# A change to a kernel

A Trainium2 kernel in raw Bass. Each change is traced through the code before it is run; then its result is given, and at the end why.

## The inputs

From the reference program:

~~~python
D_MODEL = 1024
BATCH = 1
SEQ = 512
DEPTH = 1
CHUNK = 64
N_META = 16
Q_BLOCK = 128
EPS = 1e-6
GLA_HEADS = 4
GLA_DK = 64
GLA_DV = 128
GLA_GATE_RANK = 16
GLA_TAU = 16.0
GLA_QK = GLA_HEADS * GLA_DK
GLA_VW = GLA_HEADS * GLA_DV
MLA_HEADS = 4
MLA_Q_RANK = 256
MLA_KV_RANK = 128
MLA_NOPE = 128
MLA_ROPE = 64
MLA_V = 128
MLA_OUT = MLA_HEADS * MLA_V
ROPE_BASE = 10000.0
D_MIX = GLA_VW + MLA_OUT
IN_WIDTHS = (GLA_QK, GLA_QK, GLA_VW, GLA_VW, GLA_GATE_RANK, MLA_Q_RANK, MLA_KV_RANK, MLA_ROPE)
D_IN = sum(IN_WIDTHS)
N_GROUPS = 8
EXPERTS_PER_GROUP = 8
N_EXPERTS = N_GROUPS * EXPERTS_PER_GROUP
TOP_K = 2
D_EXPERT = 512
MOE_BLOCK = 128
HG_HEADS = 8
HG_DK = 64
HG_DV = 64
HG_WIDTH = HG_HEADS * HG_DK
CONV_WIDTH = 512
CONV_K = 3
N_BRANCH = 2
PEER_HEADS = 8
PEER_NKEYS = 128
PEER_N = PEER_NKEYS * PEER_NKEYS
PEER_QDIM = 256
PEER_HALF = PEER_QDIM // 2
PEER_TOPK = 16
PEER_BLOCK = 128
IN_SPLITS = [HG_WIDTH] * 4 + [CONV_WIDTH] * 3 + [N_BRANCH * D_MODEL]
def setup_inputs(seed=0):
    out = dict(first_inputs(seed))
    for name, value in second_inputs(seed + 1).items():
        if name != "x":
            out[name + "_2"] = value
    return out
def setup_inputs(seed=0):
    import zlib
    import numpy as np
    out = dict(_drawn_inputs(seed))
    spreads = {}
    factors = {'mla_q_norm': 4.65,
     'mla_kv_norm': 3.791,
     'router_group_b': 11.61,
     'router_expert_b': 12.656,
     'hg_lb_logits_2': 4.142,
     'hg_out_norm_g_2': 12.171,
     'norm_final_g_2': 23.859,
     'gla_b_a': 3.236,
     'gla_out_norm': 6.238,
     'ffn_norm': 3.574,
     'norm_ffn_g_2': 10.805}
    for name, (base, spread) in spreads.items():
        noise = np.random.default_rng([zlib.crc32(name.encode()), seed]).standard_normal(out[name].shape)
        drawn = base * np.exp(spread * noise) if base else spread * noise
        out[name] = __import__('jax').numpy.asarray(drawn.astype(out[name].dtype))
    for name, factor in factors.items():
        out[name] = (out[name] * factor).astype(out[name].dtype)
    return out
~~~

## The kernel

This version passes the check below. Parts that the changes do not touch are left out, as marked.

~~~python
import math
from contextlib import ExitStack
import numpy as np
import concourse.bass as bass
from concourse import mybir
F32 = mybir.dt.float32
U32 = mybir.dt.uint32
I32 = mybir.dt.int32
ACT = mybir.ActivationFunctionType
ALU = mybir.AluOpType
AX = mybir.AxisListType
P = 128
D = 1024
KD = D // P
# ... lines 15 to 17 left out
NT = SEQ // P
# ... lines 19 to 21 left out
HT = SEQ // 2
FIRST, SECOND = slice(META, META + HT), slice(META + HT, L)
# ... lines 24 to 37 left out
KH = HG_W // P
PEER_H, NKEYS, TOPK = 8, 128, 16
RING = 10
# ... lines 41 to 44 left out
    at = 0
# ... lines 46 to 54 left out
        self.engine, self.sem, self.n = engine, sem, 0
# ... lines 56 to 59 left out
class Core:
    def __init__(self, nc, stack):
        self.nc, self.stack = nc, stack
        self.psum = stack.enter_context(nc.psum_tensor("psum", [P, 8, 512], F32))
        self.sems = []
    def sem(self, name):
        self.sems.append(self.nc.alloc_semaphore(name=name))
        return self.sems[-1]
    def lasting(self, name):
        return self.nc.alloc_semaphore(name="lasting_" + name)
# ... lines 70 to 73 left out
    def sb(self, name, shape, dt=F32):
        return self.stack.enter_context(self.nc.sbuf_tensor("sb_" + name, shape, dt))
# ... lines 76 to 79 left out
        self.core, self.name = core, name
# ... lines 81 to 85 left out
    def sb(self, name, shape, dt=F32):
        return self.stack.enter_context(self.core.nc.sbuf_tensor(f"{self.name}_{name}", shape, dt))
    def sem(self, name):
        return self.core.sem(f"{self.name}_{name}")
# ... lines 90 to 93 left out
        self.rows = core.sb("rows", [P, KD, 512])
# ... lines 95 to 108 left out
    core.h = core.sb("h", [P, KD, L])
    core.y = core.sb("y", [P, KD, SEQ])
    core.ones = core.sb("ones", [P, P])
    core.ident = core.sb("ident", [P, P])
    core.vec = core.sb("vec", [P, VEC_W])
    core.m3 = core.sb("m3", [P, SEQ])
FIRST_TILES = (11, 0, 1, 2, 3, 10, 8, 9, 4, 5, 6, 7)
FIRST_JOBS = ("T11", "T0", "T1", "T2", "T3", "V4", "V0", "V1", "V2", "V3", "MU", "T10", "T8", "T9", "T4", "T5",
# ... lines 117 to 121 left out
def first_mixer(core, A, y):
    nc, ps, vec, ident = core.nc, core.psum, core.vec, core.ident
    PAIRS, NC, HALF = 2, SEQ // CHUNK, L // 2
# ... lines 125 to 161 left out
        p_ps, mx, ex, pn, t_ps, t_out, pv_ps, pv_out = (
            st.sem(n) for n in ("psc", "mx", "ex", "pn", "tp", "to", "pvp", "pvo"))
        w_tile, w_ready, w_used, turns = core.w.tiles, core.w.ready, core.w.summed, core.w.turns
        core.w.turns += len(FIRST_TILES) // U
        at = {name: n for n, name in enumerate(FIRST_JOBS)}
# ... lines 167 to 576 left out
                        dve.scalar_tensor_tensor(out=xn[:, k, c], in0=h[:, k, c], scalar=vec[:, VEC["mix"]][:, k:k + 1],
                                                 in1=n_rs[:, c], op0=ALU.mult, op1=ALU.mult).then_inc(xn_ready, 1)
# ... lines 579 to 683 left out
                def normalize(n):
                    dve.wait_ge(ex, n + 1)
                    step(dve.reciprocal(stat[:, 3, n:n + 1], stat[:, 2, n:n + 1]))
                    c = keys_of(n)
                    dve.tensor_scalar(prob[:, n % 3, 0:c], prob[:, n % 3, 0:c], stat[:, 3, n:n + 1], None, ALU.mult).then_inc(pn, 1)
# ... lines 689 to 694 left out
def route(core, A, y, wr, landed, gathered, T_rows, gates, block_tok, spill):
    nc, ps, ident, h = core.nc, core.psum, core.ident, core.h
    NS = SPILL + 1
# ... lines 698 to 704 left out
        rows = core.w.rows[:].rearrange("p (i b) c -> p i (b c)", b=2)
# ... lines 706 to 717 left out
        ex = st.sb("ex", [P, NS + 1])
# ... lines 719 to 724 left out
        pick, both = room(0, [2, NT, N_EXPERTS]), room(512, [NT, N_EXPERTS])
# ... lines 726 to 954 left out
def experts(core, A, wr, landed, gathered, got, work, T_rows, Y_rows, block_tok, spill):
    nc, ps, ident = core.nc, core.psum, core.ident
    F, RING, PAIRS = D_EXPERT, MOE_RING, N_EXPERTS // 2
# ... lines 958 to 970 left out
        used = [st.sem(n) for n in ("gate", "up", "down")]
# ... lines 972 to 1015 left out
        def result_out(act, u, n, wait):
            act.wait_ge(used[DOWN], n + 1)
            act.wait_ge(stored[u], wait)
            for b in range(2):
                act.activation(yo[:, u, b * 512:(b + 1) * 512], ps[:, 6 + b], ACT.Copy).then_inc(yo_ready, 1)
# ... lines 1021 to 1143 left out
    nc, ps, ident, vec, h, xn = core.nc, core.psum, core.ident, core.vec, core.h, core.y
# ... lines 1145 to 1153 left out
        (weighed, mixed, t_ps, added, squared, gains_ready, summed, plain, inv4, root4) = (
            st.sem(n) for n in ("weighed", "mixed", "tps", "added", "sq", "gains", "sum", "plain", "inv4", "root4"))
# ... lines 1156 to 1205 left out
                def add(i):
                    dve.wait_ge(t_ps, i + 1)
                    dve.tensor_tensor(tile(h, i), tile(h, i), ps[:, 2 * i:2 * i + 2].rearrange("p b (k c) -> p (b k) c", c=P),
                                      ALU.add).then_inc(added, 1)
# ... lines 1210 to 1262 left out
    conv = [A["w_in2b"][part * KH + p] for p in range(KH) for part in (1, 2, 0)]
# ... lines 1264 to 1271 left out
def second_mixer(core, A, ya1, halo):
    nc, ps, vec, ident = core.nc, core.psum, core.vec, core.ident
    NC, NL = SEQ // CHUNK, len(LEVELS) + 1
    with core.stage("mix2") as st:
# ... lines 1276 to 1286 left out
        ga = st.sb("ga", [P, KD, SEQ])
        eb, kd = ga[:, 0:KH], ga[:, KH:KD]
        F = st.sb("F", [P, 2, KH, SEQ])
        Q, K = st.sb("Q", [P, 2, KH, SEQ]), st.sb("K", [P, 2, KH, SEQ])
# ... lines 1291 to 1309 left out
        FQG, GA, CONV, GB, BR, OUT = 0, 12, 20, 32, 40, 48
# ... lines 1311 to 1314 left out
        with nc.Block() as block:
# ... lines 1316 to 1330 left out
            def _(pe):
                def product(n):
                    pe.wait_ge(w_ready[n % U], 16 * (turns + n // U + 1))
                    turn = bank_turn(n)
# ... lines 1335 to 1355 left out
                def updates():
                    pe.wait_ge(kt_out, NT)
                    pe.wait_ge(copied, 2 * KH + NT)
                    for j in range(NC - 1):
                        i, r = j // 2, slice(CHUNK * (j % 2), CHUNK * (j % 2) + CHUNK)
                        for hd in range(HG_H):
                            c = slice(HG_D * hd, HG_D * hd + HG_D)
                            o = slice(HG_D * (hd % 2), HG_D * (hd % 2) + HG_D)
                            at = (j // 2 % 2) * 256 + (hd // 2) * HG_D
                            last = nc.tensor.matmul(ps[o, 2 * (j % 2) + j // 4, at:at + HG_D], kdt[r, i, c], v[r, i, c], start=True, stop=True)
                    last.then_inc(u_ps, 1)
                def level(n, tiles=range(NT)):
# ... lines 1368 to 1372 left out
                    for i in tiles:
# ... lines 1374 to 1377 left out
                        for hd in range(HG_H):
                            r = slice(64 * (hd % 2), 64 * (hd % 2) + 64)
                            kk = K[r, n % 2, hd // 2, c] if n < NL - 1 else k[r, hd // 2, c]
# ... lines 1381 to 1384 left out
                def outputs():
                    pe.wait_ge(s_out, 2 * NL * NT)
                    for p in range(KH):
                        for i in range(NT):
                            for half in range(2):
# ... lines 1390 to 1393 left out
                                for j in (2 * i, 2 * i + 1):
                                    last = nc.tensor.matmul(ps[r, p, j * CHUNK:(j + 1) * CHUNK], state[r, p, j],
                                                            qe[r, p, j * CHUNK:(j + 1) * CHUNK], start=False, stop=j % 2 == 1,
                                                            skip_group_check=True)
                        last.then_inc(o_ps, 1)
                def sums(p):
# ... lines 1400 to 1584 left out
            def _(dve):
# ... lines 1586 to 1646 left out
                for j in range(NC - 1):
                    at = (j // 2 % 2) * 256
# ... lines 1649 to 1689 left out
                for m in range(KD):
# ... lines 1691 to 1693 left out
                    dve.tensor_scalar(xn[:, m, 0:HT], core.h[:, m, FIRST], vec[:, VEC["ffn2"]][:, m:m + 1], None, ALU.mult).then_inc(raw, 1)
# ... lines 1695 to 1697 left out
                dve.sem_inc(next_inv, 1)
# ... lines 1699 to 1701 left out
QUERIES = 2 * PEER_H
# ... lines 1703 to 1722 stand in the diff
    if name == "query":
        return A["w_query"][m % QUERIES]
# ... lines 1725 to 1729 left out
def peer(core, A, late, halo, out):
    nc, ps, ident, h = core.nc, core.psum, core.ident, core.h
    hn = core.y
# ... lines 1733 to 1741 stand in the diff
        q = st.sb("q", [P, 2, HT])
        near = st.sb("near", [P, H, 2, 2 * NKEYS])
# ... lines 1744 to 1748 left out
        square = st.sb("square", [P, 2, K * K])
        cand, cand2, hit = square[:, 0], square[:, 1], square[:].rearrange("p s (a b) -> p s a b", b=K)
# ... lines 1751 to 1762 stand in the diff
        hr = core.w.rows[:].rearrange("p (i b) c -> p i (b c)", b=2)
# ... lines 1764 to 1794 stand in the diff
                def result_out(i):
                    sp.wait_ge(done, i + 1)
# ... lines 1797 to 1812 stand in the diff
                    sp.dma_start(out[NT - 1][:, 512 * c:512 * (c + 1)], res[:, 512 * c:512 * (c + 1)]).then_inc(saved, 16)
                sp.wait_ge(saved, 16 * NT + 16)
            @block.gpsimd
            def _(pool):
                for n in range(NT * PICKS):
                    g, slot = n // K, n % RING
                    i, j = tile_of(g), head_of(g) * K + n % K
# ... lines 1820 to 1826 stand in the diff
            @block.tensor
            def _(pe):
# ... lines 1829 to 1832 left out
                def query(m):
# ... lines 1834 to 1837 left out
                    if m == QUERIES:
                        pe.wait_ge(hn_ready, 1)
                    for k in range(KD):
# ... lines 1841 to 1873 stand in the diff
                                         start=k % 4 == 0, stop=False, skip_group_check=True)
# ... lines 1875 to 1914 left out
                def late_sum():
                    pe.wait_ge(added, KD)
                    pe.wait_ge(late_sq, KD)
# ... lines 1918 to 1945 stand in the diff
                            late_sum()
                        elif name == "conv":
# ... lines 1948 to 1950 left out
                        elif m < OUT:
                            branches(m - BR)
# ... lines 1953 to 1971 stand in the diff
                    n = place_of["query", 2 * r + 1]
# ... lines 1973 to 1975 left out
                    act.activation(q[:].rearrange("p s c -> p (s c)"), ps[:, 4], ACT.Copy).then_inc(q_out, 1)
# ... lines 1977 to 1983 stand in the diff
                    act.wait_ge(w_used[n % U], turns + n // U + 1)
                    if x >= 3:
                        act.wait_ge(conv_done, x // 3)
                    act.activation(conv_c, ps[:, 6, 0:HT], ACT.Copy).then_inc(conv_copied, 1)
                def gate_out(m):
                    n = place_of["late", m]
                    act.wait_ge(w_used[n % U], turns + n // U + 1)
                    act.activation(ga[:, m] if m < KD else gb[:, m - KD], ps[:, 6 + m % 2, 0:HT], ACT.Copy).then_inc(gated, 1)
                def sigmoids(n):
                    act.wait_ge(gated, KD * (n + 1))
                    t, ready = ((ga, sig_a), (gb[:], sig_b))[n]
                    act.activation(t, t, ACT.Sigmoid).then_inc(ready, 1)
# ... lines 1996 to 2022 stand in the diff
                    if i >= 1:
                        act.wait_ge(saved, 16 * i)
                    act.activation(res.rearrange("p (b c) -> p b c", b=2),
                                   ps[:, BANK[i]:BANK[i] + 2], ACT.Square, accum_out=stat[:, i, 0:1]).then_inc(squared, 1)
                    act.wait_ge(meaned, i + 1)
                    act.activation(stat[:, i, 3:4], stat[:, i, 2:3], ACT.Sqrt).then_inc(rooted, 1)
                def last_gelu(x):
# ... lines 2030 to 2042 stand in the diff
                    act.wait_ge(saved, 16 * i)
                    for c in range(2):
                        act.wait_ge(half_sum, c + 1)
                        act.activation(res[:, 512 * c:512 * (c + 1)], ps[:, BANK[i] + c], ACT.Square,
                                       accum_out=tail[:, c:c + 1]).then_inc(half_squared, 1)
# ... lines 2048 to 2090 stand in the diff
                last_squares()
            @block.vector
            def _(dve):
                step = Chain(dve, own)
                dve.tensor_tensor(hn[:, :, 0:HT], hn[:, :, 0:HT], first_rs.unsqueeze(1).to_broadcast([P, KD, HT]), ALU.mult).then_inc(scaled, 1)
# ... lines 2096 to 2107 left out
                def experts_found(g):
# ... lines 2109 to 2113 left out
                    dve.sem_inc(e_in, 1)
                def picks_found(g):
                    i, h = tile_of(g), head_of(g)
                    step(dve.tensor_copy(idf[:], idx[:]))
                    step(dve.tensor_scalar(part[:, 0], pos[:], 4, None, ALU.logical_shift_right))
# ... lines 2119 to 2156 stand in the diff
                    dve.wait_ge(half_squared, 1)
# ... lines 2158 to 2162 left out
                    dve.sem_inc(meaned, 1)
                    dve.wait_ge(rooted, i + 1)
                    for c in range(2):
                        dve.scalar_tensor_tensor(out=res[:, 512 * c:512 * (c + 1)], in0=ps[:, BANK[i] + c],
                                                 scalar=stat[:, i, 3:4], in1=gain[:, 512 * c:512 * (c + 1)],
                                                 op0=ALU.mult, op1=ALU.mult).then_inc(done, 1)
# ... lines 2169 to 2177 stand in the diff
                    step(dve.tensor_scalar(stat[:, i, 1:2], stat[:, i, 0:1], 1.0 / D, EPS, ALU.mult, ALU.add))
                    step(dve.reciprocal(stat[:, i, 2:3], stat[:, i, 1:2]))
                    dve.sem_inc(meaned, 1)
                    dve.wait_ge(rooted, i + 1)
                    for c in range(2):
                        last = dve.scalar_tensor_tensor(out=res[:, 512 * c:512 * (c + 1)], in0=ps[:, BANK[i] + c],
                                                        scalar=stat[:, i, 3:4], in1=gain[:, 512 * c:512 * (c + 1)],
                                                        op0=ALU.mult, op1=ALU.mult)
                    step(last)
                    dve.sem_inc(done, 1)
                def convolved(p):
                    n, w = place_of["conv", 3 * p + 2], core.vec[:, VEC["conv"]]
                    dve.wait_ge(conv_copied, p + 1)
                    dve.wait_ge(w_used[n % U], turns + n // U + 1)
                    dve.tensor_copy(cc[:, 0:2], halo[:, p])
                    step(dve.tensor_tensor(cc[:, 2:], conv_c, ps[:, 7, 0:HT], ALU.mult))
                    step(dve.tensor_scalar(yb1[:, p], cc[:, 2:], w[:, 2 * KH + p:2 * KH + p + 1], None, ALU.mult))
                    for back in (1, 2):
                        tap = (2 - back) * KH + p
                        step(dve.scalar_tensor_tensor(out=yb1[:, p], in0=cc[:, 2 - back:2 - back + HT], scalar=w[:, tap:tap + 1], in1=yb1[:, p],
                                                      op0=ALU.mult, op1=ALU.add))
                    dve.tensor_tensor(yb1[:, p], yb1[:, p], ps[:, 7, HT:], ALU.mult).then_inc(conv_done, 1)
                def merge(m):
                    n = place_of["late", BR + m]
                    if m == 0:
                        dve.wait_ge(sig_a, 1)
                        dve.wait_ge(sig_b, 1)
                    dve.wait_ge(w_used[n % U], turns + n // U + 1)
                    dve.tensor_tensor(ga[:, m], ga[:, m], ps[:, 6 + m % 2, 0:HT], ALU.mult)
                    step(dve.tensor_tensor(gb[:, m], gb[:, m], ps[:, 6 + m % 2, HT:], ALU.mult))
                    dve.tensor_tensor(ga[:, m], ga[:, m], gb[:, m], ALU.add).then_inc(merged, 1)
                def add(m):
                    n = place_of["late", OUT + m]
                    dve.wait_ge(w_used[n % U], turns + n // U + 1)
                    dve.tensor_tensor(h[:, m, SECOND], h[:, m, SECOND], ps[:, 6 + m % 2, 0:HT], ALU.add).then_inc(added, 1)
                def normalize():
                    dve.wait_ge(late_ss, 1)
                    step(dve.tensor_scalar(mean, ps[:, 6, 0:HT], 1.0 / D, EPS, ALU.mult, ALU.add))
                    step(dve.reciprocal(mean, mean))
                    dve.sem_inc(late_inv, 1)
                def normalized():
# ... lines 2219 to 2223 left out
                    dve.sem_inc(hn_ready, 1)
                for g in range(2):
# ... lines 2226 to 2254 stand in the diff
        core = Core(nc, stack)
        core.w = Weights(core)
# ... lines 2257 to 2259 left out
        with core.stage("second") as st:
            late = st.sb("late", [P, 2, KH, HT])
# ... lines 2262 to 2272 left out
def constants():
# ... lines 2274 to 2293 left out
    c["reset_main"] = np.broadcast_to(starts[MAIN], (P, SEQ))
# ... lines 2295 to 2300 stand in the diff
    order = np.zeros(P, np.float32)
    for slot in range(P):
# ... lines 2303 to 2365 left out
~~~

## The check

Each version is built for the chip and then run in the instruction-level simulator with its race detector on. The run must end, and the outputs must be finite and agree with the reference within bounds. A version can fail by a data race, a semaphore race, a deadlock, NaN or inf, wrong values, a read of memory that it has not written, or a refusal by the build. The simulator fills memory that was never written with NaN and refuses most reads of bytes that still belong to an earlier tile. The race detector takes semaphore waits and drains, with what follows from them, as order. Queue order serves between TensorE's matmuls and transposes, except in the row-tile case below; on another engine it does not order a compute instruction's write after an earlier compute instruction's read, whatever the distance. It also counts as data races, when nothing orders them, two engines on one PSUM bank and 32-partition quadrant, reads included; two matmuls from different row tiles of one tiling mode into one bank and quadrant; and two Pool instructions in which different Q7 cores both read or both write the same 16 partitions, the cores being counted from each operand's start partition. A wait on an engine's compute instruction covers its earlier compute instructions. Most reads of SBUF or PSUM bytes last written under another tensor's name are refused, padding included.

## Change 1, to the kernel above

~~~diff
--- before.py
+++ after.py
@@ -1703,20 +1703,24 @@
 GA, GB, BR, OUT = (KD * n for n in range(4))
 LATE = 4 * KD
 JOBS_AT = {}
+FAN, PART = 4, 32
+BATCH = FAN
+BATCHES = NT * PEER_H * TOPK // BATCH
+PER = TOPK // BATCH
 def _jobs():
-    for g in range(10):
-        JOBS_AT.setdefault(8 * g, []).append(("query", 6 + g))
-        if g % 2:
-            JOBS_AT.setdefault(8 * g + 4, []).append(("scores", 3 + g // 2))
+    for r in range(3, PEER_H):
+        JOBS_AT.setdefault(PER * (r - 3), []).append(("query", 2 * r))
+        JOBS_AT.setdefault(PER * (r - 3) + 1, []).append(("query", 2 * r + 1))
+        JOBS_AT.setdefault(PER * (r - 3) + 2, []).append(("scores", r))
     for j in range(3 * KH + LATE):
-        JOBS_AT.setdefault(4 + 7 * j // 4, []).append(("conv", j) if j < 3 * KH else ("late", j - 3 * KH))
-    JOBS_AT.setdefault(82, []).append(("late_sum", 0))
+        JOBS_AT.setdefault(2 + 7 * j // 8, []).append(("conv", j) if j < 3 * KH else ("late", j - 3 * KH))
+    JOBS_AT.setdefault(41, []).append(("late_sum", 0))
     for h in range(PEER_H):
-        JOBS_AT.setdefault(92 + 16 * h, []).append(("query", QUERIES + 2 * h))
-        JOBS_AT.setdefault(96 + 16 * h, []).append(("query", QUERIES + 2 * h + 1))
-        JOBS_AT.setdefault(100 + 16 * h, []).append(("scores", PEER_H + h))
-    for b, job in ((90, ("rows", 2)), (94, ("rows", 3)), (98, ("residual", 2)), (128, ("residual", 3))):
-        JOBS_AT.setdefault(b, []).append(job)
+        JOBS_AT.setdefault(46 + PER * h, []).append(("query", QUERIES + 2 * h))
+        JOBS_AT.setdefault(47 + PER * h, []).append(("query", QUERIES + 2 * h + 1))
+        JOBS_AT.setdefault(48 + PER * h, []).append(("scores", PEER_H + h))
+    JOBS_AT.setdefault(52, []).append(("residual", 2))
+    JOBS_AT.setdefault(76, []).append(("residual", 3))
 _jobs()
 TILES_ORDER = [("query", m) for m in range(2, 6)] + [job for b in sorted(JOBS_AT) for job in JOBS_AT[b] if job[0] in ("query", "conv", "late")]
 def late_weights(A, name, m):
@@ -1733,9 +1737,9 @@
     xn = core.y[:, :, HT:]
     H, K = PEER_H, TOPK
     LOW = -3.0e38
-    PICKS, BATCH, GROUPS = H * K, 2, 2 * NT * PEER_H // 2
-    BATCHES, PER = NT * PICKS // BATCH, K // BATCH
-    DIAGS = 4
+    PICKS, GROUPS = H * K, NT * PEER_H
+    TILE = PICKS // BATCH
+    BLOCKS = 4
     with core.stage("peer") as st:
         ring = st.sb("ring", [P, RING, 2 * D])
         keys = st.sb("keys", [P, 2 * H, NKEYS])
@@ -1751,12 +1755,13 @@
         top, pos = st.sb("top", [P, K]), st.sb("pos", [P, K], U32)
         part, pf = st.sb("part", [P, 2, K], U32), st.sb("pf", [P, 2, K])
         found = st.sb("found", [P, 2, K])
-        which = st.sb("which", [P, K])
         ex, sums = st.sb("ex", [P, 2, K]), st.sb("sums", [P, GROUPS, 2])
+        own_pick = st.sb("own_pick", [P, 2, 2, K])
         pick = st.sb("pick", [P, NT, PICKS], U32)
         gate, dots = st.sb("gate", [P, NT, PICKS]), st.sb("dots", [P, NT, PICKS])
-        acts, mix = st.sb("acts", [P, DIAGS, BATCH]), st.sb("mix", [P, DIAGS, BATCH])
-        diag = st.sb("diag", [P, DIAGS, BATCH, P])
+        acts, mix = st.sb("acts", [P, BLOCKS, BATCH]), st.sb("mix", [P, BLOCKS, BATCH])
+        block_of = st.sb("block", [P, BLOCKS, BATCH, PART])
+        spread = st.sb("spread", [P, PART])
         stat = st.sb("stat", [P, NT, 4])
         cc, conv_c = gb[:, 0:2].rearrange("p k c -> p (k c)")[:, 0:2 + HT], gb[:, 2]
         conv_copied, conv_done = st.sem("convc"), st.sem("convd")
@@ -1764,31 +1769,39 @@
         gain = gb[:, 0:KD // 2].rearrange("p k c -> p (k c)")
         res = late[:, 0].rearrange("p k c -> p (k c)")
         ya1, yb1 = late[:, 0], late[:, 1]
-        ga = hr[:, 2:4].rearrange("p i (k c) -> p (i k) c", c=HT)
+        ga = h[:, :, FIRST]
         sqn = gb
         mean, rs = ya1[:, 0], ya1[:, 1]
         place_of = {job: n for n, job in enumerate(TILES_ORDER)}
         first_keys, first_q, first_rs, _ = first_search(core)
         scaled = st.sem("scaled")
-        BANK = (0, 2, 6, 0)
+        BANK = (0, 2, 0, 2)
+        ROW_BANKS = ((0, 1, 2, 3, 6, 7), (4,), (6, 7), (6, 7))
         (loaded, own, q_out, s_ps, s_out, r_ps, r_out, picked, e_in, e_out, dotted, gelued, mixed, diagonal, spent,
          squared, meaned, rooted, done, saved, gain_in, gated, sig_a, sig_b, merged, added, late_sq, late_ss, late_inv,
          late_root, hn_ready) = (
             st.sem(n) for n in ("ld", "own", "qo", "sp", "so", "rp", "ro", "pick", "ei", "eo", "dot", "gelu", "mix",
                                 "diag", "spent", "sq", "mean", "root", "done", "saved", "gain", "gated", "sga", "sgb", "merged", "added", "lsq", "lss", "linv",
             "lroot", "hn"))
+        which_ready, gate_ready, turned, taken = (st.sem(n) for n in ("which", "gatev", "turned", "taken"))
         landed = [st.sem(f"row{n}") for n in range(RING)]
         half_sum, half_squared = st.sem("hsum"), st.sem("hsq")
         tail = st.sb("tail", [P, 4])
         LAST = BATCHES - 1
+        SQUARES_AT = (47, 2 * TILE + 2, 3 * TILE + 2)
         w_ready, w_used, turns = core.w.ready, core.w.summed, core.w.turns
         def tile_of(g):
-            return 2 * (g // (2 * H)) + g % 2
+            return g // H
         def head_of(g):
-            return g % (2 * H) // 2
+            return g % H
         def place(b):
             g = b // PER
             return tile_of(g), head_of(g) * K + b % PER * BATCH
+        SCORED = [("scores", r) for r in range(3)]
+        for b in range(BATCHES):
+            SCORED += [job for job in JOBS_AT.get(b, ()) if job[0] == "scores"]
+        def turns_before(b):
+            return min(GROUPS, 2 + max(0, (b + PER - 3) // PER))
         with nc.Block() as block:
             @block.sync
             def _(sp):
@@ -1797,16 +1810,17 @@
                     sp.dma_start(out[i], res).then_inc(saved, 16)
                 sp.dma_start(keys[:], A["keys"]).then_inc(loaded, 16)
                 sp.dma_start(io[:], A["iota16"]).then_inc(loaded, 16)
+                sp.dma_start(spread[:], A["spread"]).then_inc(loaded, 16)
                 for n, (name, m) in enumerate(TILES_ORDER):
                     if n >= U:
                         if (name, m) == ("query", QUERIES):
                             sp.wait_ge(hn_ready, 1)
                             sp.dma_start(gain, A["final2_rows"]).then_inc(gain_in, 16)
-                        if (name, m) == ("query", QUERIES + 10):
+                        if (name, m) == ("query", QUERIES + 8):
                             result_out(0)
-                            result_out(1)
                         sp.wait_ge(w_used[n % U], turns + n // U)
                         sp.dma_start(core.w.tiles[:, n % U], late_weights(A, name, m)).then_inc(w_ready[n % U], 16)
+                result_out(1)
                 result_out(2)
                 for c in range(2):
                     sp.wait_ge(done, NT + c)
@@ -1820,7 +1834,7 @@
                     if n % K == 0:
                         pool.wait_ge(picked, g + 1)
                     if n >= RING:
-                        pool.wait_ge(spent, n - RING + 1)
+                        pool.wait_ge(spent, (n - RING) // BATCH + 1)
                     pool.indirect_dma_start(out=ring[:, slot], out_offset=None, in_=A["peer_uv"],
                                             in_offset=bass.IndirectOffsetOnAxis(ap=pick[:, i, j:j + 1], axis=0)
                                             ).then_inc(landed[slot], 16)
@@ -1841,33 +1855,55 @@
                         last = nc.tensor.matmul(ps[:, 4, side * HT:(side + 1) * HT], core.w.tiles[:, u, k],
                                                 hn[:, k, half * HT:(half + 1) * HT], start=k == 0, stop=k == KD - 1)
                     last.then_inc(w_used[u], 1)
-                def scores(r):
+                def scores(r, taken_before):
                     if r == 1:
-                        pe.wait_ge(loaded, 32)
+                        pe.wait_ge(loaded, 48)
                     if r >= 1:
                         pe.wait_ge(q_out, r)
                         pe.wait_ge(s_out, r)
+                    if taken_before:
+                        pe.wait_ge(taken, taken_before)
                     for s in range(2):
                         for i in range(2):
                             qs, ks = (q[:, s], keys[:, 2 * (r % H) + s]) if r else (first_q[:, s], first_keys[:, s])
                             last = nc.tensor.matmul(ps[:, 5, (2 * s + i) * P:(2 * s + i + 1) * P], qs[:, i * P:(i + 1) * P],
                                                     ks, start=True, stop=True)
                     last.then_inc(s_ps, 1)
-                def rows(i, bank):
+                def turn(g, scored, parts=(0, 1)):
+                    if 0 in parts:
+                        pe.wait_ge(s_out, scored)
+                        if g >= 1:
+                            pe.wait_ge(taken, 2 * g)
+                        pe.wait_ge(which_ready, g + 1)
+                    if 1 in parts:
+                        pe.wait_ge(gate_ready, g + 1)
+                    n0, n1 = parts[0], parts[-1] + 1
+                    for a in range(FAN):
+                        for kk in range(FAN):
+                            o = ps[PART * kk:PART * kk + PART, 5, 0:2 * K].rearrange("p (s c a) -> p s c a", s=2, a=FAN)
+                            src = own_pick[:, g % 2].rearrange("p s (c k) -> p s c k", k=FAN)
+                            last = nc.tensor.matmul(o[:, n0:n1, :, a], ident[:, PART * a:PART * a + PART], src[:, n0:n1, :, kk],
+                                                    start=True, stop=True)
+                    last.then_inc(turned, 2 - len(parts) + (len(parts) - 1) * 2)
+                def rows(i, step):
+                    banks = ROW_BANKS[i]
+                    if i >= 2 and step == 0:
+                        pe.wait_ge(hn_ready, 1)
+                        pe.wait_ge(late_inv, 1)
+                    if step >= len(banks):
+                        pe.wait_ge(r_out, 8 * i + step - len(banks) + 1)
+                    a, c = step // 2, step % 2
+                    bank = banks[step % len(banks)]
+                    for k in range(4 * c, 4 * c + 4):
+                        src = hn[:, k, i * P + PART * a:i * P + PART * (a + 1)]
+                        for kk in range(FAN):
+                            last = nc.tensor.matmul(ps[PART * kk:PART * (kk + 1), bank, (k % 4) * P:(k % 4 + 1) * P], src, ident[:],
+                                                    start=True, stop=True)
+                    last.then_inc(r_ps, 1)
+                def residual(i):
                     if i >= 2:
                         pe.wait_ge(hn_ready, 1)
-                        pe.wait_ge(late_inv, 1)
-                    if i == 3:
-                        pe.wait_ge(r_out, 6)
-                    for k in range(KD):
-                        last = nc.tensor.transpose(ps[:, bank + k // 4, (k % 4) * P:(k % 4 + 1) * P],
-                                                   hn[:, k, i * P:(i + 1) * P], ident[:])
-                    last.then_inc(r_ps, 1)
-                def residual(i):
-                    if i == 2:
-                        pe.wait_ge(r_out, 8)
-                    if i == 3:
-                        pe.wait_ge(done, 1)
+                        pe.wait_ge(done, i - 1)
                     for k in range(KD):
                         nc.tensor.matmul(ps[:, BANK[i] + k // 4, (k % 4) * P:(k % 4 + 1) * P],
                                          h[:, k, META + i * P:META + (i + 1) * P], ident[:],
@@ -1918,28 +1954,62 @@
                     for m in range(KD):
                         last = nc.tensor.matmul(ps[:, 6, 0:HT], core.ones[:], sqn[:, m], start=m == 0, stop=m == KD - 1)
                     last.then_inc(late_ss, 1)
-                scores(0)
+                def mixing(b):
+                    i, j = place(b)
+                    pe.wait_ge(diagonal, BATCH * (b + 1))
+                    for c in range(2):
+                        for a in range(FAN):
+                            slot = (b * BATCH + a) % RING
+                            last = nc.tensor.matmul(ps[PART * a:PART * a + PART, BANK[i] + c], block_of[:, b % BLOCKS, a],
+                                                    ring[:, slot, D + 512 * c:D + 512 * (c + 1)],
+                                                    start=False, stop=j + BATCH == PICKS, skip_group_check=True)
+                    last.then_inc(spent, 1)
+                def last_mixing():
+                    i = NT - 1
+                    for a in range(FAN):
+                        pe.wait_ge(diagonal, BATCH * LAST + a + 1)
+                        slot = (LAST * BATCH + a) % RING
+                        for c in range(2):
+                            last = nc.tensor.matmul(ps[PART * a:PART * a + PART, BANK[i] + c], block_of[:, LAST % BLOCKS, a],
+                                                    ring[:, slot, D + 512 * c:D + 512 * (c + 1)],
+                                                    start=False, stop=True, skip_group_check=True)
+                            if a == FAN - 1:
+                                last.then_inc(half_sum, 1)
+                scores(0, 0)
                 pe.wait_ge(scaled, 1)
-                rows(0, 0)
-                rows(1, 2)
+                for step in range(6):
+                    rows(0, step)
                 query(2)
+                turn(0, 1, (0,))
+                turn(0, 1, (1,))
                 query(3)
-                pe.wait_ge(r_out, 4)
+                for step in range(6, 8):
+                    rows(0, step)
+                pe.wait_ge(r_out, 8)
                 residual(0)
                 residual(1)
-                scores(1)
+                turn(1, 1)
+                scores(1, 4)
                 query(4)
                 query(5)
-                scores(2)
+                scores(2, 4)
+                scored = 3
                 for b in range(BATCHES):
-                    i, j = place(b)
+                    if b % PER == 3 and b // PER + 2 < GROUPS:
+                        turn(b // PER + 2, scored)
+                    i = b // TILE
+                    if b % TILE == TILE - 1 and i + 1 < NT:
+                        for step in range(3):
+                            rows(i + 1, step)
+                    if b % TILE == 0 and i >= 1:
+                        for step in range(3, 8):
+                            rows(i, step)
                     for name, m in JOBS_AT.get(b, ()):
                         if name == "query":
                             query(m)
                         elif name == "scores":
-                            scores(m)
-                        elif name == "rows":
-                            rows(m, 6)
+                            scores(m, 2 * turns_before(b))
+                            scored += 1
                         elif name == "residual":
                             residual(m)
                         elif name == "late_sum":
@@ -1953,19 +2023,8 @@
                         else:
                             result(m - OUT)
                     if b < LAST:
-                        pe.wait_ge(diagonal, BATCH * (b + 1))
-                    for x in range(BATCH):
-                        if b == LAST:
-                            pe.wait_ge(diagonal, BATCH * b + x + 1)
-                        slot = (b * BATCH + x) % RING
-                        end = j + x == PICKS - 1
-                        for c in range(2):
-                            last = nc.tensor.matmul(ps[:, BANK[i] + c], diag[:, b % DIAGS, x], ring[:, slot, D + 512 * c:D + 512 * (c + 1)],
-                                                    start=False, stop=end, skip_group_check=True)
-                            if b == LAST and x == BATCH - 1:
-                                last.then_inc(half_sum, 1)
-                        if b < LAST:
-                            last.then_inc(spent, 1)
+                        mixing(b)
+                last_mixing()
             @block.scalar
             def _(act):
                 def query_out(r):
@@ -1977,7 +2036,7 @@
                 def scores_out(r):
                     act.wait_ge(s_ps, r + 1)
                     if r >= H:
-                        act.wait_ge(picked, 2 * (r - H) + 2)
+                        act.wait_ge(picked, r + 1)
                     act.activation(near[:, r % H].rearrange("p s c -> p (s c)"), ps[:, 5], ACT.Copy).then_inc(s_out, 1)
                 def conv_out(x):
                     n = place_of["conv", x]
@@ -1996,27 +2055,32 @@
                 def late_square(m):
                     act.wait_ge(added, m + 1)
                     act.activation(sqn[:, m], h[:, m, SECOND], ACT.Square).then_inc(late_sq, 1)
-                def rows_out(i, bank):
-                    act.wait_ge(r_ps, i + 1)
-                    for c in range(2):
-                        act.activation(hr[:, i, 512 * c:512 * (c + 1)], ps[:, bank + c], ACT.Copy).then_inc(r_out, 1)
+                def rows_out(i, step):
+                    a, c = step // 2, step % 2
+                    if i >= 1:
+                        act.wait_ge(dotted, PICKS * i - FAN + a + 1)
+                    act.wait_ge(r_ps, 8 * i + step + 1)
+                    bank = ROW_BANKS[i][step % len(ROW_BANKS[i])]
+                    act.activation(hr[:, a, 512 * c:512 * (c + 1)], ps[:, bank], ACT.Copy).then_inc(r_out, 1)
                 def exponentials(g):
                     act.wait_ge(e_in, g + 1)
                     act.activation(ex[:, g % 2], ex[:, g % 2], ACT.Exp, accum_out=sums[:, g, 0:1]).then_inc(e_out, 1)
                 def gelu(b):
                     i, j = place(b)
                     act.wait_ge(dotted, BATCH * (b + 1))
-                    if b >= DIAGS:
-                        act.wait_ge(mixed, b - DIAGS + 1)
-                    act.activation(acts[:, b % DIAGS], dots[:, i, j:j + BATCH], ACT.Gelu).then_inc(gelued, 1)
+                    if b >= BLOCKS:
+                        act.wait_ge(mixed, b - BLOCKS + 1)
+                    act.activation(acts[:, b % BLOCKS], dots[:, i, j:j + BATCH], ACT.Gelu).then_inc(gelued, 1)
                 def diagonals(b):
                     act.wait_ge(mixed, b + 1)
-                    if b >= DIAGS:
-                        act.wait_ge(spent, BATCH * (b - DIAGS + 1))
+                    if b == 0:
+                        act.wait_ge(loaded, 48)
+                    if b >= BLOCKS:
+                        act.wait_ge(spent, b - BLOCKS + 1)
                     for x in range(BATCH):
-                        act.activation(diag[:, b % DIAGS, x], ident[:], ACT.Copy, scale=mix[:, b % DIAGS, x:x + 1]).then_inc(diagonal, 1)
+                        act.activation(block_of[:, b % BLOCKS, x], spread[:], ACT.Copy, scale=mix[:, b % BLOCKS, x:x + 1]).then_inc(diagonal, 1)
                 def squares(i):
-                    act.wait_ge(spent, PICKS * (2 * (i // 2) + 2) - (K if i % 2 == 0 else 0))
+                    act.wait_ge(spent, TILE * (i + 1))
                     if i == 0:
                         act.wait_ge(hn_ready, 1)
                         act.wait_ge(gain_in, 16)
@@ -2030,13 +2094,13 @@
                     i, j = place(LAST)
                     act.wait_ge(dotted, BATCH * LAST + x + 1)
                     if x == 0:
-                        act.wait_ge(mixed, LAST - DIAGS + 1)
-                    act.activation(acts[:, LAST % DIAGS, x:x + 1], dots[:, i, j + x:j + x + 1], ACT.Gelu).then_inc(gelued, 1)
+                        act.wait_ge(mixed, LAST - BLOCKS + 1)
+                    act.activation(acts[:, LAST % BLOCKS, x:x + 1], dots[:, i, j + x:j + x + 1], ACT.Gelu).then_inc(gelued, 1)
                 def last_diagonal(x):
                     act.wait_ge(mixed, LAST + x + 1)
                     if x == 0:
-                        act.wait_ge(spent, BATCH * (LAST - DIAGS + 1))
-                    act.activation(diag[:, LAST % DIAGS, x], ident[:], ACT.Copy, scale=mix[:, LAST % DIAGS, x:x + 1]).then_inc(diagonal, 1)
+                        act.wait_ge(spent, LAST - BLOCKS + 1)
+                    act.activation(block_of[:, LAST % BLOCKS, x], spread[:], ACT.Copy, scale=mix[:, LAST % BLOCKS, x:x + 1]).then_inc(diagonal, 1)
                 def last_squares():
                     i = NT - 1
                     act.activation(stat[:, i, 3:4], stat[:, 0, 2:3], ACT.Sqrt)
@@ -2048,43 +2112,49 @@
                     act.wait_ge(meaned, i + 1)
                     act.activation(stat[:, i, 3:4], stat[:, i, 2:3], ACT.Sqrt).then_inc(rooted, 1)
                 scores_out(0)
-                rows_out(0, 0)
-                rows_out(1, 2)
+                for step in range(6):
+                    rows_out(0, step)
                 exponentials(0)
                 query_out(1)
+                for step in range(6, 8):
+                    rows_out(0, step)
                 exponentials(1)
                 scores_out(1)
                 query_out(2)
                 scores_out(2)
                 for b in range(BATCHES):
-                    g, at = b // PER, b % PER
+                    g, at, i = b // PER, b % PER, b // TILE
                     if b >= 1:
                         diagonals(b - 1)
-                    if b < LAST:
-                        gelu(b)
-                    for name, m in JOBS_AT.get(b - 2, ()):
+                    for name, m in JOBS_AT.get(b - 1, ()):
                         if name == "query" and m % 2 == 1:
                             query_out(m // 2)
                         elif name == "scores":
                             scores_out(m)
-                        elif name == "rows":
-                            rows_out(m, 6)
                         elif name == "conv" and m % 3 == 0:
                             conv_out(m)
                         elif name == "late" and m < BR:
                             gate_out(m)
                             if m % KD == KD - 1:
                                 sigmoids(m // KD)
-                    for name, m in JOBS_AT.get(b - 4, ()):
+                    if b % TILE == TILE - 1 and i + 1 < NT:
+                        for step in range(3):
+                            rows_out(i + 1, step)
+                    if b % TILE == 0 and i >= 1:
+                        for step in range(3, 8):
+                            rows_out(i, step)
+                    if b < LAST:
+                        gelu(b)
+                    for name, m in JOBS_AT.get(b - 2, ()):
                         if name == "late" and m >= OUT:
                             late_square(m - OUT)
                         elif name == "late_sum":
                             act.wait_ge(late_inv, 1)
                             act.activation(rs, mean, ACT.Sqrt).then_inc(late_root, 1)
-                    if at == PER // 2 and g + 2 < GROUPS:
+                    if at == 2 and g + 2 < GROUPS:
                         exponentials(g + 2)
-                    if g in (15, 16, 31) and at == 2:
-                        squares({15: 0, 16: 1, 31: 2}[g])
+                    if b in SQUARES_AT:
+                        squares(SQUARES_AT.index(b))
                 for x in range(BATCH):
                     last_gelu(x)
                     last_diagonal(x)
@@ -2119,38 +2189,59 @@
                     step(dve.tensor_scalar(part[:, 1], pos[:], K - 1, None, ALU.bitwise_and))
                     step(dve.tensor_copy(pf[:], part[:]))
                     if g == 0:
-                        dve.wait_ge(loaded, 32)
+                        dve.wait_ge(loaded, 48)
                     flat = hit.rearrange("p s a b -> p (s a) b")
                     step(dve.tensor_tensor(flat, pf[:].rearrange("p s k -> p (s k)").unsqueeze(2).to_broadcast([P, 2 * K, K]),
                                            io[:].unsqueeze(1).to_broadcast([P, 2 * K, K]), ALU.is_equal))
                     step(dve.tensor_tensor(hit, hit, idf[:].unsqueeze(2).to_broadcast([P, 2, K, K]), ALU.mult))
                     step(dve.tensor_reduce(found[:].rearrange("p s k -> p (s k)"), flat, AX.X, ALU.add))
-                    step(dve.scalar_tensor_tensor(out=which[:], in0=found[:, 0], scalar=float(NKEYS), in1=found[:, 1],
-                                                  op0=ALU.mult, op1=ALU.add))
-                    dve.tensor_copy(pick[:, i, h * K:(h + 1) * K], which[:]).then_inc(picked, 1)
+                    if g >= 2:
+                        dve.wait_ge(turned, 2 * (g - 1))
+                    dve.scalar_tensor_tensor(out=own_pick[:, g % 2, 0], in0=found[:, 0], scalar=float(NKEYS), in1=found[:, 1],
+                                             op0=ALU.mult, op1=ALU.add).then_inc(which_ready, 1)
                     dve.wait_ge(e_out, g + 1)
                     step(dve.reciprocal(sums[:, g, 1:2], sums[:, g, 0:1]))
-                    step(dve.tensor_scalar(gate[:, i, h * K:(h + 1) * K], ex[:, g % 2], sums[:, g, 1:2], None, ALU.mult))
+                    dve.tensor_scalar(own_pick[:, g % 2, 1], ex[:, g % 2], sums[:, g, 1:2], None, ALU.mult).then_inc(gate_ready, 1)
+                def picks_taken(g):
+                    i, h = tile_of(g), head_of(g)
+                    dve.wait_ge(turned, 2 * g + 1 if g == 0 else 2 * g + 2)
+                    dve.tensor_copy(pick[:, i, h * K:(h + 1) * K], ps[:, 5, 0:K]).then_inc(picked, 1)
+                    dve.sem_inc(taken, 1)
+                def gates_taken(g):
+                    i, h = tile_of(g), head_of(g)
+                    dve.wait_ge(turned, 2 * g + 2)
+                    dve.tensor_copy(gate[:, i, h * K:(h + 1) * K], ps[:, 5, K:2 * K]).then_inc(taken, 1)
                 def products(b):
                     i, j = place(b)
-                    if b % PER == 0:
-                        dve.wait_ge(r_out, 2 * i + 2)
                     for x in range(BATCH):
                         n = b * BATCH + x
                         if b == LAST and x == 0:
                             mixing(b - 1)
+                        if b % TILE == 0:
+                            dve.wait_ge(r_out, 8 * i + 2 * x + 2)
                         dve.wait_ge(landed[n % RING], 16 * (n // RING + 1))
-                        dve.tensor_tensor_reduce(ring[:, n % RING, 0:D], ring[:, n % RING, 0:D], hr[:, i], 1.0, 0.0, ALU.mult, ALU.add,
+                        dve.tensor_tensor_reduce(ring[:, n % RING, 0:D], ring[:, n % RING, 0:D], hr[:, x], 1.0, 0.0, ALU.mult, ALU.add,
                                                  dots[:, i, j + x:j + x + 1]).then_inc(dotted, 1)
                         if b == LAST:
                             last_mixing(x)
                         elif x == 0 and b >= 1:
                             mixing(b - 1)
+                            evictions(b - 1)
+                def evictions(b):
+                    for name, m in JOBS_AT.get(b, ()):
+                        if name == "conv" and m % 3 == 2:
+                            convolved(m // 3)
+                        elif name == "late" and BR <= m < OUT:
+                            merge(m - BR)
+                        elif name == "late" and m >= OUT:
+                            add(m - OUT)
+                        elif name == "late_sum":
+                            normalize()
                 def last_mixing(x):
                     i, j = place(LAST)
                     dve.wait_ge(gelued, LAST + x + 1)
-                    dve.wait_ge(diagonal, BATCH * (LAST - DIAGS + 1))
-                    dve.tensor_tensor(mix[:, LAST % DIAGS, x:x + 1], acts[:, LAST % DIAGS, x:x + 1], gate[:, i, j + x:j + x + 1],
+                    dve.wait_ge(diagonal, BATCH * (LAST - BLOCKS + 1))
+                    dve.tensor_tensor(mix[:, LAST % BLOCKS, x:x + 1], acts[:, LAST % BLOCKS, x:x + 1], gate[:, i, j + x:j + x + 1],
                                       ALU.mult).then_inc(mixed, 1)
                 def last_finish():
                     i = NT - 1
@@ -2169,9 +2260,11 @@
                 def mixing(b):
                     i, j = place(b)
                     dve.wait_ge(gelued, b + 1)
-                    if b >= DIAGS:
-                        dve.wait_ge(diagonal, BATCH * (b - DIAGS + 1))
-                    dve.tensor_tensor(mix[:, b % DIAGS], acts[:, b % DIAGS], gate[:, i, j:j + BATCH],
+                    if b % PER == 0:
+                        dve.wait_ge(taken, 2 * (b // PER) + 2)
+                    if b >= BLOCKS:
+                        dve.wait_ge(diagonal, BATCH * (b - BLOCKS + 1))
+                    dve.tensor_tensor(mix[:, b % BLOCKS], acts[:, b % BLOCKS], gate[:, i, j:j + BATCH],
                                       ALU.mult).then_inc(mixed, 1)
                 def finish(i):
                     dve.wait_ge(squared, i + 1)
@@ -2226,29 +2319,25 @@
                     keys_found(g)
                     experts_found(g)
                     picks_found(g)
+                    picks_taken(g)
+                    gates_taken(g)
                 for b in range(BATCHES):
                     g, at = b // PER, b % PER
                     products(b)
                     if g + 2 < GROUPS:
-                        if at == 1:
+                        if at == 0:
                             keys_found(g + 2)
-                        elif at == 3:
+                        elif at == 1:
                             experts_found(g + 2)
-                        elif at == 5:
+                        elif at == 2:
                             picks_found(g + 2)
-                    for name, m in JOBS_AT.get(b - 2, ()):
-                        if name == "conv" and m % 3 == 2:
-                            convolved(m // 3)
-                        elif name == "late" and BR <= m < OUT:
-                            merge(m - BR)
-                        elif name == "late" and m >= OUT:
-                            add(m - OUT)
-                        elif name == "late_sum":
-                            normalize()
-                    if ("late_sum", 0) in JOBS_AT.get(b - 5, ()):
+                        else:
+                            picks_taken(g + 2)
+                            gates_taken(g + 2)
+                    if ("late_sum", 0) in JOBS_AT.get(b - 2, ()):
                         normalized()
-                    if g in (15, 16, 31) and at == 3:
-                        finish({15: 0, 16: 1, 31: 2}[g])
+                    if b - 1 in SQUARES_AT:
+                        finish(SQUARES_AT.index(b - 1))
                 last_finish()
 def program(nc, A, out):
     with ExitStack() as stack:
@@ -2295,6 +2384,7 @@
     masks = [(s // (2 * m) == t // (2 * m)) & (s % (2 * m) < m) & (t % (2 * m) >= m) for m in LEVELS] + [s == t]
     c["level_masks"] = np.stack(masks, axis=1).astype(np.uint32)
     c["head_pairs"] = (s // HG_D == t // HG_D).astype(np.float32)
+    c["spread"] = (s % PART == np.arange(PART)[None, :]).astype(np.float32)
     c["iota16"] = np.broadcast_to(np.arange(TOPK, dtype=np.float32), (P, TOPK))
     c["before"] = (s < t).astype(np.float32)
     c["iota128"] = np.broadcast_to(np.arange(P, dtype=np.float32), (P, P))
~~~

### Trace

1. The diff hunk by hunk.
 - Jobs: BATCH goes from 2 to 4, so BATCHES = 4*8*16/4 = 128 and PER = 4. Queries and scores for heads 3 to 7 move to b = 4(r-3) onward.
 - Peer constants and tiles: TILE = 32, GROUPS = 32. `own_pick`, `block_of` and `spread` replace `which` and `diag`.
 - `ga` moves from `hr[:, 2:4]` to `h[:, :, FIRST]`. BANK becomes (0,2,0,2), and ROW_BANKS and the semaphores `which_ready`, `gate_ready`, `turned`, `taken` are new.
 - Numbering: `tile_of(g)` becomes `g // H`, `head_of(g)` becomes `g % H`.
 - sync: loads `spread` (`loaded` reaches 48) and moves `result_out(1)`. gpsimd: `spent` now counts batches.
 - tensor: `scores` gains a `taken` wait; `turn`, `rows` by step, `residual`, `mixing` and `last_mixing` change, with a new prologue and loop.
 - scalar: `rows_out` by step, `diagonals` from `spread`, new positions.
 - vector: `picks_found`, `picks_taken`, `gates_taken`, `evictions`, new positions.
 - constants: `c["spread"]`.

2. Does the new layout compute the right sum? `turn` writes partitions 32kk.., column (s, c, a), with `ident[:, 32a:32a+32]` against pick 4c+kk. Partition 32kk+r, column 4c+a therefore holds token 32a+r, pick 4c+kk. `rows` puts token 32a+r at partition 32kk+r of `hr[:, a]`, matching `hr[:, x]` in `products`. `spread` is 1 where p%32 equals the column, so `mixing` adds the four kk groups into output partitions 32a... The arithmetic agrees.

3. Are the new PSUM writes legal? Each contracts 128 partitions and writes 32 at 0, 32, 64 or 96, which are column tiles only, with no second row tile. `start=True` in `turn` clears bits in bank 5, where nothing accumulates. In `mixing`, `start=False` follows the residual's start on the same banks; the Trainium skill's PSUM page describes the bits as cleared per bank and quadrant and set per quadrant and column, and the residual covers all four quadrants and all the columns. Legal.

4. Does `ga` in `h[:, :, FIRST]` clash with the residual? `residual(0)` and `residual(1)` read those columns in the tensor prologue. `gate_out` waits `w_used` from a later tensor matmul, and that wait covers the earlier reads. Later residuals use tiles 2 and 3, the second half. No clash in the printed lines.

5. Prologue on the tensor queue, in order: `scores(0, 0)`, rows 0 to 5, `query(2)`, `turn(0, 1, (0,))`, `turn(0, 1, (1,))`, `query(3)`, rows 6 and 7, residuals, `turn(1, 1)`, `scores(1, 4)`. For g = 0: tile 0, head 0, and `near[:, 0]` is filled by `scores_out(0)`. `turn(0)` part 0 gives `turned` 2-1+0 = 1, part 1 gives 2-2+2... that needs recounting, done next.

6. The increment is `2 - len(parts) + (len(parts) - 1) * 2`. One part: 2-1+0 = 1. Two parts: 2-2+2 = 2. Group 0 therefore reaches 2 after both parts, group 1 reaches 4. `picks_taken(0)` waits 1, `gates_taken(0)` waits 2. The counts match.

7. Can the split `turn(0)` collide in bank 5? Part 1 waits `gate_ready` 1, and `picks_taken(0)` reads bank 5 after `turned` 1 while part 1 may be writing it. On the vector queue, `picks_found(0)` issues the `gate_ready` multiply before `picks_taken(0)`, so part 1 can start while the copy of `ps[:, 5, 0:K]` runs. Part 1 has no wait on `taken`: that wait sits inside `if 0 in parts` and only for g >= 1. The tensor write and vector read share bank and quadrants. Nothing printed orders these two, so this is a PSUM conflict by the check's rule. It is one candidate finding, at group 0.

8. What does group 1 need? With the new numbering g = 1 is tile 0, head 1 (1 // 8 = 0, 1 % 8 = 1). Under the old numbering it was tile 1, head 0. `scores(r)` computes both i halves for head r and `scores_out(r)` writes `near[:, r % H]`, so old groups 0 and 1 both needed only `scores(0)`. New group 1 needs head 1: `scores(1)` and `scores_out(1)`.

9. Where is `scores(1)`? On the tensor queue it stands after `turn(1, 1)`, which executes `pe.wait_ge(which_ready, 2)` and `pe.wait_ge(gate_ready, 2)`. The second `which_ready` comes only from `picks_found(1)`, after `keys_found(1)` and `experts_found(1)`. So head 1's scores are issued only after head 1's picks exist.

10. Does the scalar queue break the circle? Its order is `exponentials(0)`, `query_out(1)`, rows 6 and 7, `exponentials(1)`, `scores_out(1)`. `exponentials(1)` waits `e_in` 2, which comes from `experts_found(1)`. Hence `near[:, 1]` is written strictly after the search of group 1. Both queues show the same inversion, and `scores(1, 4)` also waits `taken` 4, which `gates_taken(1)` supplies last.

11. What does `keys_found(1)` wait for? Its lines are left out. A wait for head 1's scores, `s_out` 2, closes the cycle: vector on `scores_out(1)`, scalar on `e_in` 2, tensor on `which_ready` 2. A wait still counted by pairs of groups would instead let the search read `near[:, 1]` before anything in this stage wrote it. Neither reading gives correct picks for head 1.

12. Does the same trouble occur later? Group 2 is searched at b = 0, after `scores(2, 4)` before the loop. Group 3 is searched at b = 4, with `scores(3)` at b = 2 and its eviction on the scalar queue at b = 3. Group 16+h is searched at b = 56+4h, with scores at 48+4h. Only the prologue is inverted.

13. Loop trips. Gather n = 12 waits `spent` (12-10)//4+1 = 1. For n = 127 it waits 117//4+1 = 30, i.e. `mixing(29)`, issued before b = 31. At b = 31 `rows_out(1, 0)` waits `dotted` 125 and `products(31)` supplies it before any wait on batch 31's gelu. At b = 32, x = 0 waits `r_out` 10, from steps 0 and 1 issued at b = 31. These close. Bank 4 is free at b = 31, since `scores(7)` at b = 18 waited `q_out` 7.

14. Finish order: `squares(0)` at b = 47 follows `gelu(47)`, `finish(0)` runs at vector b = 48, and `residual(2)` at b = 52 waits `done` 1. `products(48)` needs `spent` 47, from `mixing(46)`, whose blocks come at scalar b = 47 before the squares. No second cycle there.

15. Weighing. The bank 5 overlap of step 7 depends on timing. The inversion of steps 8 to 11 holds on every schedule: group 1 was renumbered to head 1 while the prologue order of tensor and scalar queues still assumes groups 0 and 1 share head 0. With a search that waits for its own head's scores, three engines wait on each other before the first batch. A deadlock is forecast. The reservations are the unseen wait in `keys_found` and the earlier possible conflict in bank 5.

Verdict before the run: it deadlocks (chance of passing: 4 in 100).

### Result

The version failed with a data race.

~~~text
PsumBankConflict: PSUM bank conflict (core 0): DVE READ(psum) and the earlier PE WRITE(psum) both use PSUM bank 5, partitions 0-31, and nothing orders them: the earlier instruction is PE instruction #3694 and engine DVE is only synchronized with PE instructions through #3681.
Prior Instruction I-10381 :  PE Matmult out=[dt.float32@psum_set+2579:[[4096, 32], [4, 4]]] in=[dt.float32@peer_own_pick_set+16:[[64, 128], [4, 4]], dt.float32@sb_ident_set+96:[[128, 128], [1, 32]]] start_tensor_calc=True stop_tensor_calc=True tile_size=(128, 32) tile_position=(0, 0) 
Current Instruction I-15001 : DVE TensorCopy wait:S[peer_turned]>=1 out=[dt.uint32@peer_pick_set:[[512, 128], [1, 16]]] in=[dt.float32@psum_set+2560:[[4096, 128], [1, 16]]]  update:S[peer_pick]++1
~~~

## Trying a fix

Step 7 found it: `PE instruction #3694` writes column 19 of bank 5 in part 1 of `turn(0)`, while `picks_taken(0)` waits only `turned` 1, covering #3681. Its wait must count both parts. Steps 8 to 11 stand behind it, so head 1's scores move ahead of group 1.

~~~diff
--- before.py
+++ after.py
@@ -1989,6 +1989,6 @@
                 residual(0)
                 residual(1)
-                turn(1, 1)
-                scores(1, 4)
+                scores(1, 2)
+                turn(1, 2)
                 query(4)
                 query(5)
@@ -2119,6 +2119,6 @@
                 for step in range(6, 8):
                     rows_out(0, step)
+                scores_out(1)
                 exponentials(1)
-                scores_out(1)
                 query_out(2)
                 scores_out(2)
@@ -2205,5 +2205,5 @@
                 def picks_taken(g):
                     i, h = tile_of(g), head_of(g)
-                    dve.wait_ge(turned, 2 * g + 1 if g == 0 else 2 * g + 2)
+                    dve.wait_ge(turned, 2 * g + 2)
                     dve.tensor_copy(pick[:, i, h * K:(h + 1) * K], ps[:, 5, 0:K]).then_inc(picked, 1)
                     dve.sem_inc(taken, 1)
~~~

`turned` 2 now covers both parts before either copy reads bank 5. `scores(1, 2)` waits for group 0's two copies, `turn(1, 2)` waits for `scores_out(1)`, and that eviction now precedes `exponentials(1)`, so group 1 closes without a circle. The left-out wait in `keys_found` is the main risk: if it counts by pairs of groups, later heads race. Further faults in the renumbered loop may also show. Chance of passing: 62 in 100.

The patched version deadlocked.

~~~text
DeadlockException: Deadlock detected!
simulate(): machine quiescent with 39 timeline(s) still parked — deadlock:
  core 0 I-12408: parked on DeviceAcquire { device: Engine { engine: PE, component: WAIT_STAGE }, role: OTHER, parts: DeviceParts { mask: 65535, mode: 0 } }
  core 0 I-12408: parked on SemWait { wait: SyncWait { sync_type: semaphore, id: 125, ant_name: Some("peer_diag"), wait_mode: sem_ge_imm, wait_value: Some(268), wait_reg: None }, receive_overhead_ns: 29 }
  core 0 I-12409: parked on DeviceAcquire { device: Engine { engine: PE, component: WAIT_STAGE }, role: OTHER, parts: DeviceParts { mask: 65535, mode: 0 } }
  core 0 I-12410: parked on DeviceAcquire { device: Engine { engine: PE, component: WAIT_STAGE }, role: OTHER, parts: DeviceParts { mask: 65535, mode: 0 } }
[cut]
~~~

### A second try, on top of the first

The first fault is gone, and another that it hid now shows. In the message, cut after three instructions, PE waits for `peer_diag` 268 = 4*(66+1), so for `mixing(66)`. Those blocks come from `diagonals(66)` on the scalar queue at b = 67. At b = 66 that queue runs `squares(1)`, as `SQUARES_AT[1]` is 2*32+2, and waits `meaned` 2. `finish(1)` supplies it on the vector queue at b = 67, but behind `picks_taken(18)`, which waits `turned` 38. `turn(18)` stands on PE at b = 67, behind `mixing(66)`: a circle. The change's `SQUARES_AT` line set it. The entry 98 repeats it with `turn(26)`. One batch earlier would put `finish` behind `picks_found`, which waits for exponentials issued after the squares. One batch later, `finish` follows only `keys_found`, as for the first entry, 47.

~~~diff
--- before.py
+++ after.py
@@ -1789,5 +1789,5 @@
         tail = st.sb("tail", [P, 4])
         LAST = BATCHES - 1
-        SQUARES_AT = (47, 2 * TILE + 2, 3 * TILE + 2)
+        SQUARES_AT = (47, 2 * TILE + 3, 3 * TILE + 3)
         w_ready, w_used, turns = core.w.ready, core.w.summed, core.w.turns
         def tile_of(g):
~~~

At b = 67 and 99 the blocks that free `mixing(66)` and `mixing(98)` precede the squares, so the turns run and `picks_taken` ends. `finish` then follows at b = 68 and 100, where `products` needs `spent` 67 and 99 at most, both supplied. `residual(3)` at b = 76 still finds `done` 2. The run reached batch 66 without a race, which speaks for the hidden search wait; a late race or wrong values remain possible. Chance of passing: 85 in 100.

The patched version passed the check.

The run bears out the move of `SQUARES_AT`; the patched version was not run on a chip. The `turned` wait cures the race but gives up the split's early start: group 0's gathers now wait for the turn of its gates too. By the printed waits, a wait for `picked` 1 ahead of `turn(0, 1, (1,))` alone would keep it; in a `turn` that writes both parts such a wait would deadlock, since the pick copy there waits for both. For the second fault, `finish` ahead of the search branches would serve by the printed waits. "`finish` follows only `keys_found`" omits `products(68)`. No run tested the `scores(1, 2)` hunks alone; their need rests on the left-out lines of `keys_found`.

## Why change 1 failed

The rule is the check's, and the Trainium skill's page "PSUM — Partial Sum Buffer" has it too: two engines on one bank and 32-partition quadrant must be ordered, whatever the columns. Before the change no pick passed through PSUM: `pick` was copied from `which` in SBUF, and bank 5 held only scores, whose next write waits `s_out`.

For the second fault the rule is that an in-order queue must not stand at a wait whose answer another queue issues behind a wait that itself needs, directly or through further queues, something the first queue has yet to issue. Before the change the vector queue's search took nothing from the tensor engine after `s_out`, so a `finish` placed between two searches waited for no turn.

On a chip the PSUM page gives `PSUM_COLLISION` and mostly wrong data for the reader when the two overlap, disjoint columns included. Whether they would overlap here is not run.

The trace in hindsight. Step 7 found the pair exactly, but step 15 ranked it below the deadlock because it "depends on timing". That was never tested against the checker: a race detector objects to missing order, whatever the timing.

The queue order also decides which fault comes first. Before its loop over batches, the vector queue runs `picks_taken(0)` and `gates_taken(0)` ahead of `keys_found(1)`, so group 0's copy is reached before group 1 can stall.

The inversion of steps 8 to 11 stands in the printed queues; that it deadlocks is probable but not run, since the waits of `keys_found` are not printed. The patched version does not have the inversion: it issues `scores(1, 2)` before `turn(1, 2)`, and `scores_out(1)` before `exponentials(1)`.

Step 12's "Only the prologue is inverted" holds for the scores, but the loop had a deadlock of its own. Step 14 followed the first entry of `SQUARES_AT` and stopped; the other two place `finish` in a batch where `picks_taken` comes first. Step 5's abandoned recount of `turned` was put right in step 6.

To carry over. When a PSUM write is split so that a reader can start after the first part, check that the second part, if it writes the same bank and quadrants, is ordered against that reader. Rank faults by which instruction is reached first, and count missing order as a certain failure under a race detector. Where a list of positions drives a wait, trace each entry at its place within the period of the loop, not the first alone.
